# A change to a kernel

A Trainium2 kernel in raw Bass. Each change is traced through the code before it is run; then its result is given, and at the end why.

## The inputs

From the reference program:

~~~python
D_MODEL = 1024
BATCH = 1
SEQ = 1024
DEPTH = 1
CHUNK = 64
Q_BLOCK = 128
MEM_LEN = 256
EPS = 1e-6
MLA_HEADS = 4
MLA_Q_RANK = 256
MLA_KV_RANK = 128
MLA_NOPE = 64
MLA_ROPE = 32
MLA_V = 128
ROPE_THETA = 10000.0
FOX_HEADS = 4
FOX_DIM = 64
CHK_HEADS = 4
CHK_DIM = 64
CHK_LEFT = 8
BAND = (CHK_LEFT + 1) * CHUNK
REL_MAX = 128
REL_SIZE = (CHUNK - 1) + REL_MAX + 1
A_WIDTH = MLA_HEADS * MLA_V
B_WIDTH = FOX_HEADS * FOX_DIM
C_WIDTH = CHK_HEADS * CHK_DIM
MIX_WIDTH = A_WIDTH + B_WIDTH + C_WIDTH
IN_SIZES = (MLA_Q_RANK, MLA_KV_RANK, MLA_ROPE,
            B_WIDTH, B_WIDTH, B_WIDTH, FOX_HEADS,
            C_WIDTH, C_WIDTH, C_WIDTH)
IN_WIDTH = sum(IN_SIZES)
IN_SPLIT_POINTS = tuple(int(v) for v in np.cumsum(IN_SIZES)[:-1])
CROSS_HEADS = 4
CROSS_DIM = 128
CROSS_WIDTH = CROSS_HEADS * CROSS_DIM
FFN_HIDDEN = ((-(-(8 * D_MODEL) // 3) + 255) // 256) * 256
DEPTH_2 = 2
N_A = DEPTH_2 // 2
N_B = DEPTH_2 - N_A
EXPAND = 2
A_WIDTH_2 = EXPAND * D_MODEL
def setup_inputs(seed=0):
    out = dict(first_inputs(seed))
    for name, value in second_inputs(seed + 1).items():
        if name != "x":
            out[name + "_2"] = value
    return out
def setup_inputs(seed=0):
    import zlib
    import numpy as np
    out = dict(_drawn_inputs(seed))
    spreads = {}
    factors = {'norm_cross': 8.0,
     'norm_mem': 8.0,
     'norm_g_2': 4.283,
     'ada_b_2': 3.867,
     'a_scale_2': 3.146,
     'kv_norm_g_2': 8.0,
     'kv_ada_b_2': 8.0,
     'b_sinks_2': 50.548,
     'rel_bias_2': 3.385}
    for name, (base, spread) in spreads.items():
        noise = np.random.default_rng([zlib.crc32(name.encode()), seed]).standard_normal(out[name].shape)
        drawn = base * np.exp(spread * noise) if base else spread * noise
        out[name] = jnp.asarray(drawn.astype(out[name].dtype))
    for name, factor in factors.items():
        out[name] = (out[name] * factor).astype(out[name].dtype)
    return out
~~~

## The kernel

This version passes the check below. Parts that the changes do not touch are left out, as marked.

~~~python
from contextlib import ExitStack
import numpy as np
import concourse.bass as bass
from concourse import mybir
F32 = mybir.dt.float32
F32R = mybir.dt.float32r
BF16 = mybir.dt.bfloat16
ALU = mybir.AluOpType
ACT = mybir.ActivationFunctionType
AX = mybir.AxisListType
P = 128
D = 1024
T = 1024
NK = D // P
HALF = 512
QT = T // P
# ... lines 17 to 19 left out
HEADS = 4
# ... lines 21 to 26 left out
POOL_GROUPS = 4
CHUNK = 64
CHK_SPAN = 640
# ... lines 30 to 42 left out
S_FFN = S_CO + 4
FFN_STRIPS = 3 * HID
S_FFN_FULL = S_FFN + 3 * FFN_REST
S_POOL = S_FFN + 3 * FFN_TILES
POOL_STRIPS = 14
# ... lines 48 to 59 left out
C_ID, C_ONE, C_CNT, C_EPS = 0, P, 2 * P, 2 * P + 64
# ... lines 61 to 63 left out
def build(nc, dram, out):
    ctx = ExitStack()
    with ctx:
        def sem(name):
            return ctx.enter_context(nc.semaphore(name))
# ... lines 69 to 78 left out
        ystat = sb("ystat", [P, 3, 24])
# ... lines 80 to 87 left out
        ident, ones = cf[:, C_ID:C_ID + P], cf[:, C_ONE:C_ONE + P]
        eps, eps_squared = cf[:, C_EPS:C_EPS + 1], cf[:, C_EPS + 1:C_EPS + 2]
        ident_bf, chunk_mask, causal_mask = cb[:, 0:P], cb[:, P:2 * P], cb[:, 2 * P:3 * P]
        negmax, rowsum, rinv, rowmax = (small[:, i, :] for i in range(4))
        sinks = sink_row[:, :]
        def col(name, i=0, n=1):
            return cols[:, COLS[name] + i:COLS[name] + i + n]
# ... lines 95 to 98 left out
        h_hi, h_lo = sb("h_hi", [P, NK, T], F32R), sb("h_lo", [P, NK, T], F32R)
# ... lines 100 to 102 left out
        xT = sb("xT", [P, NK, T])
        ytok = xT
# ... lines 105 to 135 left out
        ps = ctx.enter_context(nc.psum_tensor("ps", [P, 8 * HALF], F32))
        def bank(b, n=HALF, at=0):
            return ps[:, b * HALF + at:b * HALF + at + n]
        def pair(p):
            return ps[:, 2 * p * HALF:2 * (p + 1) * HALF]
        chk_vec_d = nc.dram_tensor("chk_vec_d", [HEADS, P, CHK_VEC], F32, kind="Internal").ap()
        swa_vec_d = nc.dram_tensor("swa_vec_d", [SWA_HEADS, P, SWA_VEC], F32, kind="Internal").ap()
        x_spill_d = nc.dram_tensor("x_spill_d", [P, NK * T], F32, kind="Internal").ap()
        raw_loaded = [sem(f"raw_loaded{r}") for r in range(2)]
        hi_split = sem("hi_split")
# ... lines 146 to 152 stand in the diff
        mem_sq, mem_summed, latent_scaled = sem("mem_sq"), sem("mem_summed"), sem("latent_scaled")
        mem_rstd, memk_evac, memv_evac, rstd_turned, rstd_cols = (sem(n) for n in (
            "mem_rstd", "memk_evac", "memv_evac", "rstd_turned", "rstd_cols"))
# ... lines 156 to 162 left out
        y_sq, y_rms, y_scaled, y_turned, y_hi_done, y_lo_done = (sem(n) for n in (
# ... lines 164 to 178 left out
        y_inv, final_sq, final_root, end1_done = (sem(n) for n in ("y_inv", "final_sq", "final_root", "end1_done"))
# ... lines 180 to 183 left out
        def strip_split(eng, s, i=0, per=0):
            eng.wait_ge(split_ready[s % 2], s // 2 + 1 + (per // 2) * i)
        def strip_through(eng, s, i=0, per=0):
            eng.wait_ge(strip_done[s % 2], s // 2 + 1 + (per // 2) * i)
# ... lines 188 to 202 left out
        def norm_square(act, n, k, scale=1.0):
            if k >= 2:
                act.wait_ge(n["sem"]["added"], n["added"] + k - 1)
            act.activation(n["sq"] if k else n["sq_sum"], n["src"](k), ACT.Square, scale=scale).then_inc(n["sem"]["squared"], 1)
        def norm_add(dve, n, k):
            dve.wait_ge(n["sem"]["squared"], n["squared"] + k + 1)
# ... lines 209 to 214 stand in the diff
            else:
                pe.wait_ge(n["sem"]["squared"], n["squared"] + 1)
            for a in range(0, T, HALF):
                mm = pe.matmul(n["stat"][:, a:a + HALF], ones, n["sq_sum"][:, a:a + HALF], start=True, stop=True)
            mm.then_inc(n["sem"]["summed"], 1)
        def norm_root(act, n, floor=None):
            act.wait_ge(n["sem"]["summed"], n["done"] + 1)
            act.activation(n["rms"], n["stat"], ACT.Sqrt, bias=eps if floor is None else floor, scale=1.0 / (n["nk"] * P))\
               .then_inc(n["sem"]["root"], 1)
        def norm_inverse(dve, n):
            dve.wait_ge(n["sem"]["root"], n["done"] + 1)
            dve.reciprocal(n["rms"], n["rms"]).then_inc(n["sem"]["rstd"], 1)
        def norm_rstd_ready(eng, n):
            eng.wait_ge(n["sem"]["rstd"], n["done"] + 1)
# ... lines 229 to 246 left out
        def split_scale(dve, p, k):
            i = p["at"][k]
            dve.wait_ge(norm_lo, p["split"] + i - 1)
            dve.scalar_tensor_tensor(out=p["tmp"][:, i % 2, :], in0=p["src"](k), scalar=p["gain"](k), in1=p["norm"]["rms"],
                                     op0=ALU.mult, op1=ALU.mult).then_inc(norm_scaled, 1)
        def split_low(dve, p, k):
# ... lines 253 to 255 left out
            if p["norm"]:
                dve.scalar_tensor_tensor(out=p["lo"](k), in0=p["tmp"][:, i % 2, :], scalar=p["shift"](k), in1=hi,
                                         op0=ALU.add, op1=ALU.subtract).then_inc(norm_lo, 1)
# ... lines 259 to 278 left out
        n_cross = norm_plan(x_tile, NK, sq2[:, :], sq_sum2[:, :], rms2[:, :], stat_pair(3))
        n_ffn = norm_plan(x_tile, NK, sq3[:, :], sq_sum3[:, :], rms3[:, :], stat_pair(3))
        n_end1 = norm_plan(x_tile, NK, sq3[:, :], sq_sum3[:, :], rms3[:, :], stat_pair(0))
        n_pool = norm_plan(x_tile, NK, sq4[:, :], sq_sum4[:, :], rms4[:, :], stat_pair(1), "b")
        n_kv = norm_plan(x_tile, NK, sq5[:, :], sq_sum5[:, :], rms5[:, :], stat_pair(3))
        n_fin = norm_plan(x_tile, NK, sq5[:, :], sq_sum5[:, :], rms5[:, :], stat_pair(3))
# ... lines 285 to 321 left out
        def h_pieces(order=range(NK)):
            return [(k, h_hi[:, k, :], h_lo[:, k, :]) for k in order]
        all_h = h_pieces()
        def as_split(pe, p):
# ... lines 326 to 333 stand in the diff
            a["slot"], a["before"], ends, at = {}, {}, [], 0
            for u, unit in enumerate(units):
                a["slot"][u] = at % 4
                at += -(-unit["n"] // HALF)
# ... lines 338 to 343 left out
            for u in a["steps"]:
                if 0 <= u < len(units):
                    a["of_unit"][u] = []
                    for b0 in range(0, len(units[u]["values"]), 4):
                        e = ("dve", "act")[w % 2]
                        copies[e] += 1
# ... lines 350 to 356 stand in the diff
            a["batches"] = batches
            a["last_w"] = {u: bs[-1][1] for u, bs in a["of_unit"].items()}
            return a
        def ended(a, u):
            return u // a["per"] - 1 if u > 0 and u % a["per"] == 0 and u <= len(a["units"]) else None
# ... lines 362 to 369 left out
        def unit_probs(a, u):
            slot = a["slot"][u]
            return a["probs"][:, slot:slot + -(-a["units"][u]["n"] // HALF), :].rearrange("p s n -> p (s n)")[:, 0:a["units"][u]["n"]]
        def attention_pe(pe, a, ready=None):
            units, per = a["units"], a["per"]
            def scores(u):
                unit, old = units[u], a["before"][u]
                if ready:
                    ready(pe, u)
                if old is not None and units[old]["bias"] is None:
                    pe.wait_ge(a["exp_done"], old + 1)
                elif old is not None:
                    pe.wait_ge(a["max_ready"], old + 1)
# ... lines 383 to 386 left out
                mm.then_inc(a["scored"], 1)
            def turn(u):
                pe.wait_ge(a["exp_done"], u + 1)
                probs = unit_probs(a, u)
                for b, w, b0, nb in a["of_unit"][u]:
# ... lines 392 to 395 left out
                    mm.then_inc(a["turned"], 1)
            def weigh(u):
                unit, g = units[u], u // per
# ... lines 399 to 402 left out
                for b, w, b0, nb in a["of_unit"][u]:
# ... lines 404 to 407 left out
                    mm.then_inc(a["weighted"], 1)
            def turn_group(g):
                b = a["of_group"][g]
                batch_copied(pe, a, b - 2)
                pe.wait_ge(a["normed"], g + 1)
                src = a["finish"]["osb"](g)
                for j in range(4):
                    mm = pe.transpose(bank(4 + b % 2, P, j * P), src[:, j * P:(j + 1) * P], ident)
                mm.then_inc(a["o_turned"], 1)
            for u in a["steps"]:
                if 0 <= u < len(units):
                    turn(u)
                if u + a["ahead"] < len(units):
# ... lines 421 to 428 stand in the diff
                unit, old = units[u], a["before"][u]
                dve.wait_ge(a["scored"], u + 1)
                s = unit_scores(a, u)
                if unit["bias"] is None:
                    dve.tensor_reduce(negmax[:, u:u + 1], s, AX.X, ALU.max, negate=True).then_inc(a["max_ready"], 1)
# ... lines 434 to 444 stand in the diff
                        dve.wait_ge(a["turned"], w + 1)
                        need(dve, a["weighted"], w - 3)
                        dve.tensor_copy(a["pt"][:, w % 4, 0:nb * P], bank(4 + b % 2, nb * P)).then_inc(a["copied_dve"], 1)
            def sink(g):
                u0, u1 = g * per, (g + 1) * per
# ... lines 450 to 464 stand in the diff
                if a["finish"]:
                    need(dve, a["o_turned"], g - a["finish"]["depth"] + 1)
                dve.tensor_tensor(dst, o, rinv[:, u0:u1].unsqueeze(2).to_broadcast([P, per, dv]), ALU.mult)\
                   .then_inc(a["normed"], 1)
            def finish_group(g):
                f = a["finish"]
                src = bank(4 + a["of_group"][g] % 2)
                dve.wait_ge(a["o_turned"], g + 1)
                turned = src.rearrange("p (f q) -> p f q", q=P)
                if f["gate"] is None:
                    dve.wait_ge(a["o_hi"], g + 1)
                    dve.tensor_tensor(f["lo"](g), turned, rows(f["hi"](g)), ALU.subtract).then_inc(a["o_mid"], 1)
                else:
                    need(dve, a["o_lo"], g)
                    dve.tensor_tensor(gtmp[:, :].rearrange("p (f q) -> p f q", q=P), turned, f["gate"](g), ALU.mult)\
                       .then_inc(a["o_mid"], 1)
            def split_gated(g):
                f = a["finish"]
                dve.wait_ge(a["o_hi"], g + 1)
# ... lines 484 to 502 stand in the diff
                unit, old = units[u], a["before"][u]
                act.wait_ge(a["max_ready"], u + 1)
                if unit["bias"] is None and old is not None:
                    act.wait_ge(a["turned"], a["last_w"][old] + 1)
                p = unit_probs(a, u)
                act.activation(p, unit_scores(a, u) if unit["bias"] is None else p, ACT.Exp,
                               bias=negmax[:, u:u + 1], accum_out=rowsum[:, u:u + 1]).then_inc(a["exp_done"], 1)
            def copy(u):
                for b, w, b0, nb in a["of_unit"][u]:
                    if a["batches"][b][0] == "act":
                        act.wait_ge(a["turned"], w + 1)
                        need(act, a["weighted"], w - 3)
                        act.copy(a["pt"][:, w % 4, 0:nb * P], bank(4 + b % 2, nb * P)).then_inc(a["copied_act"], 1)
            def sink(g):
                u0, u1 = g * per, (g + 1) * per
                act.wait_ge(a["sink_arg"], g + 1)
                act.activation(rowmax[:, u0:u1], rinv[:, u0:u1], ACT.Exp).then_inc(a["sink_exp"], 1)
            def finish_group(g):
                f = a["finish"]
                if f["gate"] is None:
                    act.wait_ge(a["o_turned"], g + 1)
                    src = bank(4 + a["of_group"][g] % 2).rearrange("p (f q) -> p f q", q=P)
                else:
                    act.wait_ge(a["o_mid"], g + 1)
# ... lines 527 to 539 stand in the diff
        def key_banks(n):
            return [(lo, min(lo + HALF, n)) for lo in range(0, n, HALF)]
        def unit(scores, n, values, bias=None, sink=None, sink_index=None):
            return dict(scores=scores, n=n, values=values, dv=values[0].shape[-1], bias=bias, sink=sink, sink_index=sink_index)
        mix_units = []
        for t in range(QT):
# ... lines 546 to 561 left out
        for t in range(QT):
            q_tok = slice(t * P, (t + 1) * P)
            first = max(0, t - 4)
            for h in range(HEADS):
# ... lines 566 to 569 left out
                mix_units.append(unit(sc, n, [vbc[:, kb, 256 + h * HD:256 + (h + 1) * HD] for kb in range(first, t + 1)],
                                      bias=chk_bias[:, h, CHK_SPAN - n:CHK_SPAN]))
# ... lines 572 to 577 left out
        for t in range(QT):
            first = max(0, t - 1)
            n = (t + 1 - first) * P
            for h in range(SWA_HEADS):
                r = slice(HD * (h % 2), HD * (h % 2) + HD)
                kv = h // 8
                swa_units.append(unit(
                    [[(swa_q[r, h // 2, t * P:(t + 1) * P], swa_k[r, kv, first * P:(t + 1) * P], 0, n)]], n,
                    [swa_v[:, kb, kv * HD:(kv + 1) * HD] for kb in range(first, t + 1)],
                    bias=swa_bias[:, h, 2 * P - n:2 * P], sink=sinks[:, h:h + 1], sink_index=h // 8 * 8))
        mix_columns = ((0, 512), (512, 768), (768, 1024))
        att_mix = attention_plan("mix", mix_units, HEADS, 2, p1, pt1, None)
        att_mix["dst"] = lambda g: ytok[:, g % QT, mix_columns[g // QT][0]:mix_columns[g // QT][1]]
        def mixed_square(act, g):
            a, b = mix_columns[g // QT]
            act.wait_ge(att_mix["normed"], g + 1)
# ... lines 594 to 600 stand in the diff
        att_swa = attention_plan("swa", swa_units, 8, 3, p3, pt3, dict(
            osb=lambda g: osb3[:, :], depth=1,
            gate=lambda g: swa_z[:, 4 * (g % 2):4 * (g % 2) + 4, (g // 2) * P:(g // 2 + 1) * P],
            hi=lambda g: h_hi[:, 4 * (g % 2):4 * (g % 2) + 4, (g // 2) * P:(g // 2 + 1) * P],
            lo=lambda g: h_lo[:, 4 * (g % 2):4 * (g % 2) + 4, (g // 2) * P:(g // 2 + 1) * P]))
# ... lines 606 to 618 left out
        def _(sp):
            def load_strip(s, i=0, per=0):
# ... lines 621 to 624 left out
                sp.dma_start(raw[:, s % 2, :], src).then_inc(raw_loaded[s % 2], 16)
            def load_ada(i, k):
                need(sp, ada_summed, 8 * i + (k - 2 if k >= 3 else (-1, 0, -2)[k]))
                src = dram["ada"][i * 8 + k] if isinstance(i, int) else \
                    dram["ada"][bass.ds(i * 8 + k, 1)].rearrange("a p n -> p (a n)")
                sp.dma_start(ada_raw[:, k % 3, :], src).then_inc(ada_loaded[k % 3], 16)
            sp.dma_start(cols[:, :], dram["cols"]).then_inc(consts_in, 16)
            sp.dma_start(cf[:, :], dram["cf"]).then_inc(consts_in, 16)
# ... lines 633 to 640 stand in the diff
            sp.dma_start(chk_one[1], dram["chk_one"][P:REL_SIZE, :]).then_inc(onehot_in, 16)
            sp.dma_start(swa_one, dram["swa_one"]).then_inc(onehot_in, 16)
            sp.dma_start(chk_tab[0], dram["chk_tab"][0:P, :]).then_inc(onehot_in, 16)
            sp.dma_start(chk_tab[1], dram["chk_tab"][P:REL_SIZE, :]).then_inc(onehot_in, 16)
            sp.dma_start(swa_tab, dram["swa_tab"]).then_inc(onehot_in, 16)
            sp.dma_start(aug_q[:, :], dram["aug"][0]).then_inc(aug_in, 16)
            sp.dma_start(aug_k[:, :], dram["aug"][1]).then_inc(aug_in, 16)
            with sp.Fori(1, S_FFN // 2) as i:
# ... lines 649 to 666 left out
        def _(pool):
            def split(r, i=0):
# ... lines 669 to 672 left out
                pool.tensor_tensor(hi, raw[:, r, :], ones[:, 0:1].to_broadcast([P, D]), ALU.mult).then_inc(hi_split, 1)
# ... lines 674 to 686 left out
        def _(pe):
# ... lines 688 to 754 left out
            for t in range(QT):
# ... lines 756 to 761 left out
                mm.then_inc(ukv_tile if t < QT - 1 else strip_done[S_UKV % 2], 1)
# ... lines 763 to 772 left out
            def mix_ready(eng, u):
# ... lines 774 to 779 left out
                if u == QT * HEADS:
                    eng.wait_ge(aug_done, 16 * 6)
                if u == 2 * QT * HEADS:
# ... lines 783 to 788 stand in the diff
                    for t in range(4):
                        mm = pe.transpose(bank(4 + j % 4, P, t * P), ytok[:, 4 * c + t, f * P:(f + 1) * P], ident)
                    mm.then_inc(y_turned, 1)
            def mixed_tile(f):
# ... lines 793 to 799 stand in the diff
                strip_split(pe, s)
                need(pe, wo_res, j - 1)
                product(pe, pair(j % 2), s % 2, all_h, before=mixed_tile if j == 0 else None,
# ... lines 803 to 818 left out
            pe.wait_ge(att_cross["o_mid"], QT)
# ... lines 820 to 827 left out
            def ffn_group(i, hid, first, ada):
                s0, per = (S_FFN, 0) if first else (S_FFN_FULL, FFN_STRIPS)
# ... lines 830 to 849 left out
                        pe.wait_ge(n_ffn["sem"]["root"], n_ffn["done"] + 1)
# ... lines 851 to 885 left out
            def pool_group(i):
                s0, per = S_POOL, POOL_STRIPS
# ... lines 888 to 891 left out
                        pe.wait_ge(n_end1["sem"]["root"], n_end1["done"] + 1)
                        pe.wait_ge(n_pool["sem"]["root"], n_pool["done"] + 1)
# ... lines 894 to 957 left out
            pe.wait_ge(att_swa["o_lo"], 2 * QT)
# ... lines 959 to 965 left out
        def _(act):
            chain = [0]
            def link(ins):
                chain[0] += 1
                ins.then_inc(act_chain, 1)
                act.wait_ge(act_chain, chain[0])
# ... lines 972 to 977 left out
                   .then_inc(mem_sq, 1)
            act.wait_ge(mem_summed, 1)
# ... lines 980 to 986 stand in the diff
            act.copy(tok_rstd[:, 0:2], bank(4, 2 * P).rearrange("p (t c) -> p t c", c=P)[:, :, 0]).then_inc(rstd_cols, 1)
            norm_root(act, n_mix)
            strip_through(act, S_MEMV + 3)
            act.wait_ge(rstd_cols, 1)
            for m in range(2):
                act.activation(mem_v[:, m, :], bank(2 + m), ACT.Copy, scale=tok_rstd[:, m:m + 1]).then_inc(memv_evac, 1)
            act.wait_ge(vec_summed, 1)
            act.copy(chk_vec[:, 0:HALF], bank(4)[0:HEADS, :]).then_inc(vec_copied, 1)
            act.copy(chk_vec[:, HALF:CHK_VEC], bank(5, CHK_VEC - HALF)[0:HEADS, :]).then_inc(vec_copied, 1)
            act.copy(swa_vec, bank(0, SWA_VEC)[0:SWA_HEADS, :]).then_inc(vec_copied, 1)
            act.wait_ge(rstd_turned, 2)
            act.copy(tok_rstd[:, 2:2 + QT], pair(3).rearrange("p (t c) -> p t c", c=P)[:, :, 0]).then_inc(rstd_cols, 1)
# ... lines 999 to 1002 left out
            act.wait_ge(n_mix["sem"]["squared"], n_mix["squared"] + NK)
            act.dma_start(mraw[64:P, 4:6, :], dram["rope"]).then_inc(rope_in, 16)
# ... lines 1005 to 1009 left out
            for t in range(0, QT, 2):
                act.activation(vbc[:, t, :], bank(t), ACT.Copy, scale=tok_rstd[:, 2 + t:3 + t]).then_inc(v_evac[0], 1)
# ... lines 1012 to 1015 left out
            act.wait_ge(n_cq["sem"]["added"], n_cq["added"] + 1)
# ... lines 1017 to 1021 left out
            act.activation(mraw[0:HEADS, 5, :], mraw[0:HEADS, 5, :], ACT.Ln, bias=ones[0:HEADS, 0:1]).then_inc(fox_log, 1)
# ... lines 1023 to 1026 left out
            part = [mraw[0:HEADS, 5, :].bitcast(BF16)[:, 0:T], mraw[0:HEADS, 5, :].bitcast(BF16)[:, T:2 * T],
                    mraw[0:HEADS, 4, :].bitcast(BF16)[:, 0:T]]
            for r in range(3):
                act.dma_start(aug_q[r:P:32, :], part[r]).then_inc(aug_done, 16)
                act.dma_start(aug_k[r + 3:P:32, :], part[r]).then_inc(aug_done, 16)
# ... lines 1032 to 1036 left out
            for h in range(HEADS):
                act.copy(mla_k[NOPE:NOPE + ROPE, h, :], mraw[32:64, 5, :]).then_inc(kr_copied, 1)
            act.wait_ge(ukv_k, 1)
            link(act.copy(mla_k[0:NOPE, 0, :], pair(0)[0:NOPE, :]))
            act.copy(mla_k[0:NOPE, 1, :], pair(0)[NOPE:P, :]).then_inc(ukv_act, 1)
            for t in range(0, QT, 2):
                act.wait_ge(ukv_tile, t + 1)
                act.copy(mla_v[:, t, :], bank(4 + t % 4)).then_inc(ukv_act, 1)
            for h in range(HEADS):
                if h < 3:
                    act.wait_ge(uq_tile, h + 1)
                else:
# ... lines 1049 to 1070 stand in the diff
            for k in range(NK):
                if k < NK - 1:
                    act.wait_ge(h_free, k + 1)
# ... lines 1074 to 1077 left out
            norm_square(act, n_cross, NK - 1)
            norm_root(act, n_cross)
            attention_act(act, att_cross)
            act.activation(cact[:, :], col("c", 0, 8), ACT.Silu).then_inc(cact_ready, 1)
# ... lines 1082 to 1096 left out
            def ffn_group(i, hid, first):
                g0 = 0 if first else FFN_REST + HID * i
                for j in range(hid):
# ... lines 1100 to 1102 left out
                    act.copy(act_hi[:, j, :], gated[:, j % 2, :]).then_inc(ffn_hi, 1)
# ... lines 1104 to 1107 left out
            act.activation(final_eps[:, :], final_eps[:, :], ACT.Sqrt).then_inc(final_root, 1)
# ... lines 1109 to 1180 left out
        def _(dve):
            chain = [0]
            def link(ins):
                chain[0] += 1
                ins.then_inc(dve_chain, 1)
                dve.wait_ge(dve_chain, chain[0])
# ... lines 1187 to 1243 left out
            for j in range(8):
                dstf, factor = ((fox_q, HD ** -0.5), (fox_k, 1.0), (chk_q, HD ** -0.5), (chk_k, 1.0))[j // 2]
                strip_through(dve, S_FEAT + 4 + j)
                dve.scalar_tensor_tensor(out=dstf[:, j % 2, :], in0=pair(j % 2), scalar=factor, in1=rms[:, :],
                                         op0=ALU.mult, op1=ALU.mult).then_inc(feat_evac, 1)
# ... lines 1249 to 1261 left out
            for t in range(1, QT, 2):
# ... lines 1263 to 1266 left out
                dve.tensor_copy(mla_v[:, t, :], bank(4 + t % 4)).then_inc(ukv_dve, 1)
            for h in range(HEADS):
# ... lines 1269 to 1273 left out
                link(dve.tensor_tensor(mraw[32:64, 3, :], pair(h % 2)[64:96, :], mraw[64:96, 4, :], ALU.mult))
                link(dve.tensor_tensor(mraw[32:64, 4, :], pair(h % 2)[96:128, :], mraw[96:128, 4, :], ALU.mult))
                dve.tensor_tensor(mla_q[NOPE:NOPE + ROPE, h, :], mraw[32:64, 3, :], mraw[32:64, 4, :], ALU.add)\
# ... lines 1277 to 1290 stand in the diff
                    dve.scalar_tensor_tensor(out=h_lo[:, f, c * HALF:(c + 1) * HALF], in0=bank(4 + j % 4), scalar=col("outn", f),
                                             in1=rows(h_hi[:, f, c * HALF:(c + 1) * HALF]), op0=ALU.mult, op1=ALU.subtract)\
# ... lines 1293 to 1304 stand in the diff
            norm_add(dve, n_cross, NK - 1)
            norm_inverse(dve, n_cross)
            norm_rstd_ready(dve, n_cross)
            for j in range(4):
                strip_through(dve, S_CQ + j)
                dve.scalar_tensor_tensor(out=cross_q[:, j, :], in0=pair(j % 2), scalar=P ** -0.5, in1=rms2[:, :],
                                         op0=ALU.mult, op1=ALU.mult).then_inc(cq_evac, 1)
            attention_dve(dve, att_cross, link)
            for o in range(8):
                if o % 2 == 0:
                    dve.wait_ge(co_tile, o // 2 + 1)
# ... lines 1316 to 1327 stand in the diff
            norm_add(dve, n_ffn, NK - 1)
            norm_inverse(dve, n_ffn)
            norm_rstd_ready(dve, n_ffn)
            dve.wait_ge(cact_ready, 1)
            link(dve.tensor_tensor(final_eps[:, :], col("final", 0, 8), col("final", 0, 8), ALU.mult))
            dve.tensor_scalar(final_eps[:, :], final_eps[:, :], EPS, None, ALU.add).then_inc(final_sq, 1)
            def ada_add(i, k):
                r = k % 3
                dve.wait_ge(ada_loaded[r], 16 * ((3, 3, 2)[r] * i + k // 3 + 1))
                if k == 0:
                    dve.tensor_scalar(ada_acc[:, :], ada_raw[:, r, :], cact[:, 0:1], None, ALU.mult).then_inc(ada_summed, 1)
                else:
                    dve.wait_ge(ada_summed, 8 * i + k)
                    dve.scalar_tensor_tensor(out=ada_acc[:, :], in0=ada_raw[:, r, :], scalar=cact[:, k:k + 1],
                                             in1=ada_acc[:, :], op0=ALU.mult, op1=ALU.add).then_inc(ada_summed, 1)
            def ffn_group(i, hid, first, ada, end=False):
                s0, per = (S_FFN, 0) if first else (S_FFN_FULL, FFN_STRIPS)
                g0, o0, f0 = (0, 0, 0) if first else (FFN_REST + HID * i, 8 + 8 * i, 6 + 4 * i)
                for j in range(hid):
                    strip_through(dve, s0 + 2 * j, i, per)
                    need(dve, ffn_lo, g0 + j - 1)
                    dve.tensor_tensor(gated[:, j % 2, :], pair(0), rms3[:, :], ALU.mult).then_inc(ffn_gate, 1)
                    strip_through(dve, s0 + 2 * j + 1, i, per)
                    dve.wait_ge(ffn_silu, g0 + j + 1)
                    dve.tensor_tensor(gated[:, j % 2, :], gated[:, j % 2, :], pair(1), ALU.mult).then_inc(ffn_mul, 1)
                    dve.wait_ge(ffn_mul, g0 + j + 1)
                    dve.tensor_tensor(gated[:, j % 2, :], gated[:, j % 2, :], rms3[:, :], ALU.mult).then_inc(ffn_done, 1)
# ... lines 1355 to 1360 left out
                for o in range(8):
                    st = 2 * hid + o // tiles
                    if o % tiles == tiles - 1:
                        strip_through(dve, s0 + st, i, per)
# ... lines 1365 to 1367 left out
                    dve.tensor_tensor(xT[:, o, :], xT[:, o, :], pair(2 + o % 2), ALU.add).then_inc(ffn_res, 1)
                    if ada and o in (1, 3):
                        ada_add(i, 6 + o // 2)
                    if ada and o == 6:
# ... lines 1372 to 1380 stand in the diff
            dve.wait_ge(ada_read, 4)
            for n, (name, at_scale) in enumerate((("g0", 8), ("g1", 32), ("kvg", 56))):
                ins = dve.scalar_tensor_tensor(out=gmod[:, n, :], in0=adav[:, at_scale:at_scale + 8], scalar=1.0,
                                               in1=col(name, 0, 8), op0=ALU.add, op1=ALU.mult)
                link(ins)
            dve.tensor_tensor(gmod[:, 0, :], gmod[:, 0, :], col("final", 0, 8), ALU.mult).then_inc(ada_ready, 1)
            ffn_group(4, HID, False, False, end=True)
# ... lines 1388 to 1396 left out
            for k in range(NK):
                dve.scalar_tensor_tensor(out=xT[:, k, :], in0=xT[:, k, :], scalar=col("final", k), in1=rms3[:, :],
                                         op0=ALU.mult, op1=ALU.mult).then_inc(end1_done, 1)
# ... lines 1400 to 1403 left out
            for g, window in enumerate(POOL_WINDOWS):
                s0 = S_POOL + POOL_STRIPS * g
                for j in range(4):
# ... lines 1407 to 1413 left out
                    dve.scalar_tensor_tensor(out=dst[:, 16:], in0=src[:, 16:], scalar=1.0 / window, in1=pair(j % 2),
                                             op0=ALU.mult, op1=ALU.subtract).then_inc(pool_p, 1)
                    dve.wait_ge(pool_phi, 4 * g + j + 1)
                    dve.tensor_tensor(p_lo[:, j, :], dst[:, 16:], rows(p_hi[:, j, :]), ALU.subtract).then_inc(pool_plo, 1)
                for half in range(2):
                    for e in range(2):
# ... lines 1420 to 1427 left out
                        dve.scalar_tensor_tensor(out=(pool_a, pool_b)[e][:, 16:], in0=pair(e), scalar=col("ascale", 4 * g + t),
                                                 in1=sz[:, e, :], op0=ALU.mult, op1=ALU.mult).then_inc(pool_g, 1)
# ... lines 1430 to 1434 left out
                for o in range(8):
                    if o % 2 == 0:
                        dve.wait_ge(pool_tile, 6 * g + 2 + o // 2 + 1)
                    else:
                        strip_through(dve, s0 + 10 + o // 2)
# ... lines 1440 to 1447 stand in the diff
            split_scaled(dve, sp_kv)
            split_scaled(dve, sp_q)
# ... lines 1450 to 1455 left out
            attention_dve(dve, att_swa, link)
            for j in range(8):
                strip_through(dve, S_BOUT + j)
                if j == 0:
# ... lines 1460 to 1467 stand in the diff
            dve.wait_ge(out_scaled, NK)
            for k in range(NK - len(POOL_OUT)):
                dve.tensor_tensor(out_sb[:, k, :], out_sb[:, k, :], rms5[:, :], ALU.mult).then_inc(out_dve, 1)
# ... lines 1471 to 1555 left out
def kernel(**inputs):
# ... lines 1557 to 1574 left out
    dram, feed = {}, {}
    for name, a in arrays.items():
        dram[name] = nc.dram_tensor("in_" + name, a.shape, mybir.dt.from_np(a.dtype), kind="ExternalInput").ap()
# ... lines 1578 to 1583 left out
~~~

## The check

Each version is built for the chip and then run in the instruction-level simulator with its race detector on. The run must end, and the outputs must be finite and agree with the reference within bounds. A version can fail by a data race, a semaphore race, a deadlock, NaN or inf, wrong values, a read of memory that it has not written, or a refusal by the build. The simulator fills memory that was never written with NaN and refuses most reads of bytes that still belong to an earlier tile.

## Change 1, to the kernel above

~~~diff
--- before.py
+++ after.py
@@ -146,7 +146,7 @@
         split_ready = [sem(f"split_ready{q}") for q in range(2)]
         strip_done = [sem(f"strip_done{q}") for q in range(2)]
         consts_in, late_in, mem_in, onehot_in, aug_in = (sem(n) for n in ("consts_in", "late_in", "mem_in", "onehot_in", "aug_in"))
-        x_in = [sem(f"x_in{k}") for k in range(NK)]
+        x_in = [sem(f"x_in{k}") for k in range(NK // 2)]
         dve_chain, act_chain = sem("dve_chain"), sem("act_chain")
         vec_summed, vec_copied, vec_out, chk_in = sem("vec_summed"), sem("vec_copied"), sem("vec_out"), sem("chk_in")
         chk_ready = sem("chk_ready")
@@ -209,6 +209,8 @@
             if k >= 2:
                 dve.wait_ge(n["sem"]["added"], n["added"] + k - 1)
             dve.tensor_tensor(n["sq_sum"], n["sq_sum"], n["sq"], ALU.add).then_inc(n["sem"]["added"], 1)
+        def late_tiles(o):
+            return [k for k in ((o - 1, o) if o == NK - 2 else (o - 1,)) if 0 < k and o < NK - 1]
         def norm_sum(pe, n):
             if n["nk"] > 1:
                 pe.wait_ge(n["sem"]["added"], n["added"] + n["nk"] - 1)
@@ -326,8 +328,12 @@
             return lambda j: split_there(pe, p, p["order"][j])
         def attention_plan(name, units, per_group, ahead, probs, pt, finish):
             a = dict(units=units, per=per_group, ahead=ahead, probs=probs, pt=pt, finish=finish)
-            a["steps"] = range(-ahead, len(units) + 4)
-            for s in ("scored", "max_ready", "exp_done", "turned", "copied_dve", "copied_act", "weighted", "normed"):
+            a["steps"] = range(-ahead, len(units) + 8)
+            a["lag"] = 0 if units[0]["sink"] is None else 1
+            a["n_biased"] = 0
+            if any(unit["bias"] is not None for unit in units):
+                a["biased"] = sem(f"{name}_biased")
+            for s in ("scored", "max_ready", "exp_done", "turned", "copied_dve", "copied_act", "weighted", "inverse", "normed"):
                 a[s] = sem(f"{name}_{s}")
             for s in ("o_turned", "o_mid", "o_hi", "o_lo") if finish else ():
                 a[s] = sem(f"{name}_{s}")
@@ -350,7 +356,7 @@
                         a["of_unit"][u].append((len(batches), w, b0, min(4, len(units[u]["values"]) - b0)))
                         batches.append((e, copies[e], w))
                         w += 1
-                g = ended(a, u - 2)
+                g = ended(a, u - 2 - a["lag"])
                 if finish and g is not None:
                     a["of_group"][g] = len(batches)
                     batches.append(("group", g + 1, None))
@@ -421,8 +427,8 @@
                     scores(u + a["ahead"])
                 if 0 < u <= len(units):
                     weigh(u - 1)
-                if a["finish"] and ended(a, u - 2) is not None:
-                    turn_group(ended(a, u - 2))
+                if a["finish"] and ended(a, u - 2 - a["lag"]) is not None:
+                    turn_group(ended(a, u - 2 - a["lag"]))
         def attention_dve(dve, a, link):
             units, per = a["units"], a["per"]
             def maximum(u):
@@ -434,11 +440,15 @@
                     return
                 if old is not None:
                     dve.wait_ge(a["turned"], a["last_w"][old] + 1)
-                link(dve.tensor_tensor_reduce(unit_probs(a, u), s, unit["bias"], 1.0, -3.0e38,
-                                              ALU.add, ALU.max, rowmax[:, u:u + 1]))
-                floor = -3.0e38 if unit["sink"] is None else unit["sink"]
-                dve.tensor_scalar(negmax[:, u:u + 1], rowmax[:, u:u + 1], floor, -1.0, ALU.max, ALU.mult)\
-                   .then_inc(a["max_ready"], 1)
+                dve.tensor_tensor_reduce(unit_probs(a, u), s, unit["bias"], 1.0, -3.0e38,
+                                         ALU.add, ALU.max, rowmax[:, u:u + 1]).then_inc(a["biased"], 1)
+            def floor(u):
+                unit = units[u]
+                if unit["bias"] is not None:
+                    a["n_biased"] += 1
+                    dve.wait_ge(a["biased"], a["n_biased"])
+                    dve.tensor_scalar(negmax[:, u:u + 1], rowmax[:, u:u + 1], -3.0e38 if unit["sink"] is None else unit["sink"],
+                                      -1.0, ALU.max, ALU.mult).then_inc(a["max_ready"], 1)
             def copy(u):
                 for b, w, b0, nb in a["of_unit"][u]:
                     if a["batches"][b][0] == "dve":
@@ -450,15 +460,18 @@
                 s0 = units[u0]["sink_index"]
                 dve.wait_ge(a["max_ready"], u1)
                 dve.tensor_tensor(rinv[:, u0:u1], sinks[:, s0:s0 + per], negmax[:, u0:u1], ALU.add).then_inc(a["sink_arg"], 1)
-            def normalise(g):
+            def row_sums(g):
                 u0, u1 = g * per, (g + 1) * per
-                dv = units[u0]["dv"]
                 if units[u0]["sink"] is not None:
                     dve.wait_ge(a["sink_exp"], g + 1)
                     link(dve.tensor_tensor(rowsum[:, u0:u1], rowsum[:, u0:u1], rowmax[:, u0:u1], ALU.add))
                 else:
                     dve.wait_ge(a["exp_done"], u1)
-                link(dve.reciprocal(rinv[:, u0:u1], rowsum[:, u0:u1]))
+                dve.reciprocal(rinv[:, u0:u1], rowsum[:, u0:u1]).then_inc(a["inverse"], 1)
+            def normalise(g):
+                u0, u1 = g * per, (g + 1) * per
+                dv = units[u0]["dv"]
+                dve.wait_ge(a["inverse"], g + 1)
                 dve.wait_ge(a["weighted"], a["last_w"][u1 - 1] + 1)
                 o = bank(6 + g % 2, per * dv).rearrange("p (h d) -> p h d", d=dv)
                 dst = (a["finish"]["osb"](g) if a["finish"] else a["dst"](g)).rearrange("p (h d) -> p h d", d=dv)
@@ -484,19 +497,29 @@
                 dve.tensor_tensor(f["lo"](g), gtmp[:, :].rearrange("p (f q) -> p f q", q=P), rows(f["hi"](g)),
                                   ALU.subtract).then_inc(a["o_lo"], 1)
             gated_outputs = a["finish"] and a["finish"]["gate"] is not None
+            lag = a["lag"]
             for u in a["steps"]:
-                if a["finish"] and ended(a, u - 3) is not None:
-                    finish_group(ended(a, u - 3))
-                if 0 <= u < len(units):
+                if a["finish"] and ended(a, u - 3 - lag) is not None:
+                    finish_group(ended(a, u - 3 - lag))
+                if u + a["ahead"] < len(units):
+                    if units[u + a["ahead"]]["bias"] is None and 0 <= u < len(units):
+                        copy(u)
+                    maximum(u + a["ahead"])
+                    if units[u + a["ahead"]]["bias"] is not None and 0 <= u < len(units):
+                        copy(u)
+                    floor(u + a["ahead"])
+                elif 0 <= u < len(units):
                     copy(u)
-                if u + a["ahead"] < len(units):
-                    maximum(u + a["ahead"])
-                if ended(a, u) is not None and units[0]["sink"] is not None:
+                if ended(a, u) is not None and lag:
                     sink(ended(a, u))
-                if ended(a, u - 1) is not None:
-                    normalise(ended(a, u - 1))
-                if gated_outputs and ended(a, u - 3) is not None:
-                    split_gated(ended(a, u - 3))
+                if ended(a, u - lag) is not None:
+                    row_sums(ended(a, u - lag))
+                if ended(a, u - 1 - lag) is not None:
+                    normalise(ended(a, u - 1 - lag))
+                if a.get("after_dve") and ended(a, u - 2) is not None:
+                    a["after_dve"](dve, ended(a, u - 2))
+                if gated_outputs and ended(a, u - 5 - lag) is not None:
+                    split_gated(ended(a, u - 5 - lag))
         def attention_act(act, a):
             units, per = a["units"], a["per"]
             def exponential(u):
@@ -527,13 +550,13 @@
                     src = gtmp[:, :].rearrange("p (f q) -> p f q", q=P)
                 act.copy(f["hi"](g), src).then_inc(a["o_hi"], 1)
             for u in a["steps"]:
-                if a["finish"] and ended(a, u - 3) is not None:
-                    finish_group(ended(a, u - 3))
+                if a["finish"] and ended(a, u - 3 - a["lag"]) is not None:
+                    finish_group(ended(a, u - 3 - a["lag"]))
                 if 0 <= u < len(units):
                     copy(u)
                 if 0 <= u + a["ahead"] - 1 < len(units):
                     exponential(u + a["ahead"] - 1)
-                if ended(a, u) is not None and units[0]["sink"] is not None:
+                if ended(a, u) is not None and a["lag"]:
                     sink(ended(a, u))
                 if a.get("after_act") and ended(a, u - 2) is not None:
                     a["after_act"](act, ended(a, u - 2))
@@ -594,7 +617,31 @@
             need(act, y_sq, g - 1)
             act.activation(sq[:, (g % 2) * HALF:(g % 2) * HALF + b - a], ytok[:, g % QT, a:b], ACT.Square,
                            accum_out=ystat[:, 0, g:g + 1]).then_inc(y_sq, 1)
-        att_mix["after_act"] = mixed_square
+        def mixed_root(act, part):
+            a, b = mix_columns[part]
+            act.wait_ge(y_sq, QT * (part + 1))
+            act.activation(ystat[:, 1, QT * part:QT * (part + 1)], ystat[:, 0, QT * part:QT * (part + 1)], ACT.Sqrt, bias=eps,
+                           scale=1.0 / (b - a)).then_inc(y_rms, 1)
+        def mixed_inverse(dve, part):
+            dve.wait_ge(y_rms, part + 1)
+            dve.reciprocal(ystat[:, 2, QT * part:QT * (part + 1)], ystat[:, 1, QT * part:QT * (part + 1)]).then_inc(y_inv, 1)
+            dve.wait_ge(y_inv, part + 1)
+        def mixed_scale(dve, part, t):
+            a, b = mix_columns[part]
+            g = QT * part + t
+            dve.tensor_scalar(ytok[:, t, a:b], ytok[:, t, a:b], ystat[:, 2, g:g + 1], None, ALU.mult).then_inc(y_scaled, 1)
+        def mixed_act(act, g):
+            mixed_square(act, g)
+            if g % QT == QT - 1 and g // QT < 2:
+                mixed_root(act, g // QT)
+        def mixed_dve(dve, g):
+            if g >= QT and g % QT >= 2:
+                part = g // QT - 1
+                if g % QT == 2:
+                    mixed_inverse(dve, part)
+                for t in ((0, 1), (2, 3), (4,), (5,), (6,), (7,))[g % QT - 2]:
+                    mixed_scale(dve, part, t)
+        att_mix["after_act"], att_mix["after_dve"] = mixed_act, mixed_dve
         att_cross = attention_plan("cross", cross_units, HEADS, 3, p2, pt2, dict(
             osb=lambda g: osb2[:, g % 2, :], depth=2, gate=None,
             hi=lambda g: h_hi[:, 0:4, g * P:(g + 1) * P], lo=lambda g: h_lo[:, 0:4, g * P:(g + 1) * P]))
@@ -633,8 +680,8 @@
             sp.dma_start(mem_raw[:, :, :], dram["memT"]).then_inc(mem_in, 16)
             for s in range(2):
                 load_strip(s)
-            for k in range(NK):
-                sp.dma_start(xT[:, k, :], dram["xT"][:, k, :]).then_inc(x_in[k], 16)
+            for k in range(0, NK, 2):
+                sp.dma_start(xT[:, k:k + 2, :], dram["xT"][:, k:k + 2, :]).then_inc(x_in[k // 2], 16)
             sp.dma_start(cb[:, :], dram["cb"]).then_inc(late_in, 16)
             sp.dma_start(sinks, dram["sinks"].to_broadcast([P, SWA_HEADS])).then_inc(late_in, 16)
             sp.dma_start(chk_one[0], dram["chk_one"][0:P, :]).then_inc(onehot_in, 16)
@@ -783,6 +830,7 @@
                     eng.wait_ge(chk_ready, 2)
             attention_pe(pe, att_mix, mix_ready)
             def turn_mixed(f):
+                pe.wait_ge(y_scaled, QT if f < 4 else 2 * QT if f < 6 else 3 * QT)
                 for c in range(2):
                     j = 2 * f + c
                     need(pe, y_lo_done, j - 3)
@@ -793,7 +841,6 @@
                 if f + 1 < NK:
                     turn_mixed(f + 1)
                 pe.wait_ge(y_lo_done, 2 * f + 2)
-            pe.wait_ge(y_scaled, 24)
             turn_mixed(0)
             for j in range(8):
                 s = S_WO + j
@@ -980,7 +1027,7 @@
             split_there(act, sp_mem)
             act.activation(mem_raw[:, 0, :], bank(6, MEM), ACT.Sqrt, bias=eps, scale=1.0 / D).then_inc(mem_rstd, 1)
             for k in range(NK):
-                act.wait_ge(x_in[k], 16)
+                act.wait_ge(x_in[k // 2], 16)
                 split_high(act, sp_mix, k)
                 norm_square(act, n_mix, k)
             act.wait_ge(rstd_turned, 1)
@@ -1049,22 +1096,16 @@
                     strip_through(act, S_UQ)
                 act.mul(mla_q[0:NOPE, h, :], pair(h % 2)[0:NOPE, :], (NOPE + ROPE) ** -0.5).then_inc(uq_act, 1)
             attention_act(act, att_mix)
-            act.wait_ge(y_sq, 24)
-            act.activation(ystat[:, 1, 0:8], ystat[:, 0, 0:8], ACT.Sqrt, bias=eps, scale=1.0 / 512).then_inc(y_rms, 1)
-            act.activation(ystat[:, 1, 8:24], ystat[:, 0, 8:24], ACT.Sqrt, bias=eps, scale=1.0 / 256).then_inc(y_rms, 1)
-            act.wait_ge(y_inv, 1)
-            for g, (a, b) in enumerate(mix_columns):
-                for t in range(1, QT, 2):
-                    act.activation(ytok[:, t, a:b], ytok[:, t, a:b], ACT.Copy, scale=ystat[:, 2, 8 * g + t:8 * g + t + 1])\
-                       .then_inc(y_scaled, 1)
             for f in range(NK):
+                if f == 2:
+                    mixed_root(act, 2)
                 for c in range(2):
                     j = 2 * f + c
                     act.wait_ge(y_turned, j + 1)
                     act.activation(h_hi[:, f, c * HALF:(c + 1) * HALF], bank(4 + j % 4), ACT.Copy, scale=col("outn", f)).then_inc(y_hi_done, 1)
             act.wait_ge(y_turned, 16)
-            for k in range(NK):
-                act.dma_start(xT[:, k, :], dram["xT"][:, k, :]).then_inc(x_in[k], 16)
+            for k in range(0, NK, 2):
+                act.dma_start(xT[:, k:k + 2, :], dram["xT"][:, k:k + 2, :]).then_inc(x_in[k // 2], 16)
             for k in range(NK - 1):
                 act.wait_ge(wo_res, k + 1)
                 norm_square(act, n_cross, k)
@@ -1277,14 +1318,11 @@
                    .then_inc(uq_dve, 1)
             dve.wait_ge(aug_done, 16 * 6)
             attention_dve(dve, att_mix, link)
-            dve.wait_ge(y_rms, 2)
-            dve.reciprocal(ystat[:, 2, :], ystat[:, 1, :]).then_inc(y_inv, 1)
-            dve.wait_ge(y_inv, 1)
-            for g, (a, b) in enumerate(mix_columns):
-                for t in range(0, QT, 2):
-                    dve.tensor_scalar(ytok[:, t, a:b], ytok[:, t, a:b], ystat[:, 2, 8 * g + t:8 * g + t + 1], None, ALU.mult)\
-                       .then_inc(y_scaled, 1)
             for f in range(NK):
+                if f == 2:
+                    mixed_inverse(dve, 2)
+                    for t in range(QT):
+                        mixed_scale(dve, 2, t)
                 for c in range(2):
                     j = 2 * f + c
                     dve.wait_ge(y_hi_done, j + 1)
@@ -1293,12 +1331,11 @@
                        .then_inc(y_lo_done, 1)
             for j in range(NK):
                 strip_through(dve, S_WO + j)
-                dve.wait_ge(x_in[j], 32)
+                dve.wait_ge(x_in[j // 2], 32)
                 dve.tensor_tensor(xT[:, j, :], xT[:, j, :], pair(j % 2), ALU.add).then_inc(wo_res, 1)
-                if 2 <= j < NK - 1:
-                    norm_add(dve, n_cross, j - 1)
+                for k in late_tiles(j):
+                    norm_add(dve, n_cross, k)
                 if j == NK - 2:
-                    norm_add(dve, n_cross, j)
                     for k in range(NK - 1):
                         split_low(dve, sp_cross, k)
             split_low(dve, sp_cross, NK - 1)
@@ -1316,12 +1353,11 @@
                 else:
                     strip_through(dve, S_CO + o // 2)
                 dve.tensor_tensor(xT[:, o, :], xT[:, o, :], pair(o % 2), ALU.add).then_inc(co_res, 1)
-                if 2 <= o < NK - 1:
-                    norm_add(dve, n_ffn, o - 1)
+                for k in late_tiles(o):
+                    norm_add(dve, n_ffn, k)
                 if 5 <= o < NK - 1:
                     split_low(dve, sp_ffn, o - 1)
                 if o == NK - 2:
-                    norm_add(dve, n_ffn, o)
                     for k in (6, 0, 1, 2, 3):
                         split_low(dve, sp_ffn, k)
             split_low(dve, sp_ffn, NK - 1)
@@ -1372,9 +1408,9 @@
                         dve.wait_ge(ada_cols, i + 1)
                         dve.tensor_tensor(adav[:, bass.ds(i * 16, 16)], bank(0, 16), cols[:, bass.ds(i * 16 + COLS["adab"], 16)], ALU.add)\
                            .then_inc(ada_read, 1)
-                    if end and o >= 2:
-                        norm_add(dve, n_pool, o - 1)
-                        norm_add(dve, n_end1, o - 1)
+                    for k in late_tiles(o) if end else ():
+                        norm_add(dve, n_pool, k)
+                        norm_add(dve, n_end1, k)
             ffn_group(0, FFN_REST, True, False)
             with dve.Fori(0, 4) as i:
                 ffn_group(i, HID, False, True)
@@ -1440,8 +1476,8 @@
                     need(dve, pool_res, 8 * g + o - 7)
                     dve.scalar_tensor_tensor(out=xT[:, o, :], in0=pair(o % 2), scalar=adav[:, 16 + o:17 + o],
                                              in1=xT[:, o, :], op0=ALU.mult, op1=ALU.add).then_inc(pool_res, 1)
-                    if g == POOL_GROUPS - 1 and o >= 2:
-                        norm_add(dve, n_kv, o - 1)
+                    for k in late_tiles(o) if g == POOL_GROUPS - 1 else ():
+                        norm_add(dve, n_kv, k)
             norm_add(dve, n_kv, NK - 1)
             norm_inverse(dve, n_kv)
             norm_rstd_ready(dve, n_kv)
@@ -1460,8 +1496,8 @@
                     dve.wait_ge(x_again, 16)
                 dve.scalar_tensor_tensor(out=xT[:, j, :], in0=pair(j % 2), scalar=adav[:, 40 + j:41 + j],
                                          in1=xT[:, j, :], op0=ALU.mult, op1=ALU.add).then_inc(bout_res, 1)
-                if j >= 2:
-                    norm_add(dve, n_fin, j - 1)
+                for k in late_tiles(j):
+                    norm_add(dve, n_fin, k)
             norm_add(dve, n_fin, NK - 1)
             norm_inverse(dve, n_fin)
             norm_rstd_ready(dve, n_fin)
~~~

### Trace

1. The hunks, in order.
   - `x_in` shrinks from 8 to 4 semaphores.
   - `late_tiles(o)` is a new list helper.
   - `attention_plan` gains `lag`, `biased`, `inverse` and longer `steps`. Group batches move by `lag`, and so does PE `turn_group`.
   - DVE `maximum` splits into `maximum` and `floor`. `normalise` splits into `row_sums` and `normalise`. The step order changes, and an `after_dve` hook appears.
   - Act `finish_group` moves by `lag`.
   - `mixed_root`, `mixed_inverse` and `mixed_scale` run part by part through hooks (`ystat`, `ytok`, `y_rms`, `y_inv`, `y_scaled`).
   - The x load goes two tiles per DMA.
   - In PE `turn_mixed`, `pe.wait_ge(y_scaled, 24)` gives way to 8, 16 or 24 by `f`.
   - The Act and DVE blocks after attention are cut down to part 2.
   - `norm_add` calls use `late_tiles`.

2. `x_in`. Each pair DMA adds 16 to `x_in[k // 2]`. Act waits for 16 for k=0..7. The reload `act.dma_start(xT[:, k:k + 2, :]...)` brings each to 32, and DVE waits `x_in[j // 2], 32`. The second DMA is issued only after `y_turned` reaches 16, long after the first was awaited, so two DMAs never share a count in flight. The values agree.

3. `late_tiles`. o=1 gives k=0, which `0 < k` drops. o=2 gives 1, o=5 gives 4, o=6 gives 5 and 6, o=7 gives nothing. Seven tiles are then completed by the separate `norm_add(..., NK - 1)`. For `n_cross`, Act squares tile 6 after `wo_res` 7, which DVE has incremented before its add, so nothing circular appears there. The Act orders for `n_pool`, `n_kv` and `n_fin` are left out.

4. Does the new bias path let `floor` read an unfinished `rowmax`? `tensor_tensor_reduce(...).then_inc(a["biased"], 1)` is the sole increment. `n_biased` counts 1, 2, 3 as `floor` is traced, and `floor(u)` follows `maximum(u)` in the same step. The wait meets exactly its own reduce. `max_ready` follows, so Act sees the biased scores written. Closed.

5. Can `maximum(u+ahead)` before `copy(u)` deadlock? In the mix part `ahead` is 2. For a middle chunk unit with n=640, there are 5 values and two batches, w and w+1. `maximum(u+2)` needs `scored` u+3 and the turn of the unit that held its slots, at latest u. PE does `turn(u)` first, and its two batches need batches b-2 copied, which belong to u-1; those copies stand in DVE and Act step u-1. `scores(u+2)` needs `max_ready` of u, given by `floor(u)` at step u-2. `copy(u)` needs `weighted` w-3, and with at most two batches per unit w-4 belongs to u-2 or earlier, weighed at PE step u-1. No cycle.

6. Swa with lag 1, per 8. For a group ending at e: sink at step e, `row_sums` at e+1, `normalise` at e+2, PE `turn_group` at e+3, DVE `finish_group` at e+4, `split_gated` at e+6. For the last group e is the unit count, and `steps` reaches count+7, so all run. `finish_group(g)` needs `o_lo` of g, and the split of g-1 sits at e-8+6 = e-2, earlier. `rinv` is overwritten by the reciprocal only after `sink_exp`, when Act has read it, and `normalise` waits `inverse` g+1. Closed.

7. The part-wise scaling. At Act group 7, `mixed_root(act, 0)` waits `y_sq` 8, then `y_rms` becomes 1. DVE at group 10 runs `mixed_inverse` with `y_rms` 1 and `y_inv` 1, and scales t=0,1; groups 11 to 15 scale 2 and 3, then 4, 5, 6, 7. So `y_scaled` is 8 after group 15. Groups 18 to 23 take it to 16. After attention, at f=2, part 2 takes it to 24. `ystat` columns 0:8, 8:16, 16:24 are separate. Each scale follows the squares of its part through `y_rms`. PE thresholds 8, 16 and 24 match columns 0:512, 512:768, 768:1024. The data in `ytok` is ordered.

8. What else did `pe.wait_ge(y_scaled, 24)` order? The transposes write `bank(4 + j % 4, P, t * P)`, which are banks 4 to 7. Attention uses banks 4 and 5 for turned probabilities and 6 and 7 for outputs: `o = bank(6 + g % 2, per * dv)`. Formerly 24 scales followed the reciprocal of `ystat`, after every `normed`, so every read of banks 6 and 7 was over.

9. Now the last groups. Group 22 is in bank 6 and group 23 in bank 7. DVE `normalise(23)` waits `weighted` of the last batch, then reads bank 7. PE after its last `weigh` leaves `attention_pe`; `finish` is None, so `steps` adds no wait there. `turn_mixed(0)` waits `y_scaled` 8, met since group 15. It writes banks 4 (j=0) and 5 (j=1). Their last readers are the probability copies; the lines of `weigh` that wait for them are left out, but weighing consumes `pt`.

10. Next is `mixed_tile(0)`, which opens with `turn_mixed(1)` before its own `pe.wait_ge(y_lo_done, 2 * f + 2)`. j=2 goes to bank 6 under `need(pe, y_lo_done, -1)`, and j=3 to bank 7 under `need(pe, y_lo_done, 0)`; no earlier increment is demanded of a count that starts at zero. The wait for f=1 is again `y_scaled` 8.

11. Could another wait order `normalise(23)` before j=3? `strip_split(pe, s)` is about weight strips, and the printed DVE code after attention splits none. `need(pe, wo_res, -1)` is empty. `y_scaled` 16 would do it, since group 23's scale of t=7 follows `normalise(23)` on DVE, but PE asks for it only at f=4. `weigh` in group 23 can at most ask that an earlier user of bank 7, group 21, is normed. Group 23 has no later weighing to ask after it. Nothing printed joins DVE's read of bank 7 to PE's write of it.

12. Timing does not rescue it. DVE must notice `weighted` and read 256 columns of bank 7, while PE goes on through its own queue. The Trainium skill's PSUM page states that TensorE writing while VectorE reads one bank and quadrant is a collision that the hardware does not arbitrate, and that order must come from semaphores. Both accesses span all 128 partitions, and the first 256 columns also overlap in bytes.

13. Other places, briefly. `turn_mixed(6)` waits `y_scaled` 24, given by DVE at f=2, which needs only `y_hi_done` 4 and Act's `mixed_root(act, 2)` at its own f=2; no cycle. Semaphores change by +2 `biased`, +3 `inverse`, -4 `x_in`, net +1; the total is left out.

14. Weighing. The arithmetic, counts and step orders hold. The removed full wait also guarded output banks 6 and 7, and its replacement at 8 is satisfied many groups too early. The forecast is an unordered PE write against DVE's `normalise` read in bank 7, and likewise bank 6 for group 22, at the end of the mix attention.

Verdict before the run: it fails with a data race (chance of passing: 10 in 100).

### Result

The version failed with a data race.

~~~text
PsumBankConflict: PSUM bank conflict (core 0): DVE READ(ps) and the earlier PE WRITE(ps) both use PSUM bank 7, partitions 0-31, and nothing orders them: the earlier instruction is PE instruction #2109 and engine DVE is only synchronized with PE instructions through #2093.
Prior Instruction I-3089 :  PE Matmult out=[dt.float32@ps_set+3968:[[4096, 128], [1, 128]]] in=[dt.float32@cf_set:[[322, 128], [1, 128]], dt.float32@xT_set+7296:[[8192, 128], [1, 128]]] start_tensor_calc=True stop_tensor_calc=True is_transpose=True tile_size=(128, 128) tile_position=(0, 0)  update:S[y_turned]++1
Current Instruction I-12682 : DVE TensorTensor wait:S[mix_weighted]>=144 out=[dt.float32@xT_set+7936:[[8192, 128], [1, 256]]] in=[dt.float32@ps_set+3584:[[4096, 128], [1, 256]], dt.float32@small_set+348:[[512, 128], [1, 4], [0, 64]]] op=AluOpType.mult  update:S[mix_normed]++1
~~~

## Trying a fix

Steps 9 to 11 found it. The PE write at `ps_set+3968` (bank 7, column 384) is `turn_mixed(1)` at c=1, t=3. The DVE read at `ps_set+3584`, waiting `S[mix_weighted]>=144`, is `normalise(23)`. Only the removed 24-wait held PE back; a repair needs PE to await `normed` 24 before banks 6 and 7.

~~~diff
--- before.py
+++ after.py
@@ -832,4 +832,6 @@
             def turn_mixed(f):
                 pe.wait_ge(y_scaled, QT if f < 4 else 2 * QT if f < 6 else 3 * QT)
+                if f == 1:
+                    pe.wait_ge(att_mix["normed"], 3 * QT)
                 for c in range(2):
                     j = 2 * f + c
~~~

`normed` ends at 24, one count for each of 3 * QT groups, and each count follows its DVE read. At f=1 PE therefore reaches banks 6 and 7 after `normalise(22)` and `normalise(23)`, while f=0 stays early in banks 4 and 5. All mix weighing precedes the wait in PE's queue, so no cycle arises. The remaining risk is a second fault behind this one, in the swa lag or the `late_tiles` orders, whose Act lines are partly left out. Chance of passing: 82 in 100.

The patched version passed the check.

The run shows that the bank 7 pair is ordered and that the check finds no second fault behind it; the patched version was not run on a chip. The patch cures the fault. "PE to await `normed` 24 before banks 6 and 7" most likely asks too much for bank 6: `normalise(22)` precedes `copy(94)` on DVE, and PE weighs the result of that copy before the transposes, presumably after a wait in left-out lines. So j = 2 gives up its overlap with `normalise(23)`; part-wise scaling stays.

## Why change 1 failed

The deciding rule, in the message and the Trainium skill's PSUM page, is that two engines on one bank and quadrant need an order. Before the change, `pe.wait_ge(y_scaled, 24)` protected these lines, since all 24 scales followed every `normed`. A chip would be exposed too: the hardware neither stalls nor arbitrates, and the transposes `t` = 0 and 1 of j = 3 can overwrite columns still to be read (not run).

The trace in hindsight. The forecast was right, by the right cause. Steps 8 to 11 decided it: the wait cut to 8, then bank 7 at j = 3. The result settles step 11's doubt for bank 7.

One claim is most likely false. Step 14 says "likewise bank 6 for group 22". Group 22 ends at step 92, so `normalise(22)` stands at DVE step 93, before `copy(94)` and `copy(95)`. Each of those units has two batches, alternating between DVE and Act, and PE weighs them before the transposes. Bank 6 was therefore likely ordered, given the copy wait in left-out lines of `weigh`; the message names only bank 7. The patched version waits ahead of both banks. Step 9's claim about banks 4 and 5 rested on those left-out lines too.

To carry over. When a full-count wait is cut to partial counts so that a later phase starts early, list every buffer and PSUM bank the old wait protected, and find for each last access by another engine a remaining chain of waits that orders the new access after it.
